# A change to a kernel

A Trainium2 kernel in raw Bass for eight cores. Each change is traced through the code before it is run; then its result is given, and at the end why.

## The inputs

From the reference program:

~~~python
D_MODEL = 1024
BATCH = 1
SEQ = 1024
DEPTH = 1
MEM_LEN = 256
HEAD_DIM = 64
POOL_WINDOWS = (2, 4, 8, 16)
POOL_GROUPS = len(POOL_WINDOWS)
POOL_WIDTH = D_MODEL // 4
POOL_CH = POOL_WIDTH // POOL_GROUPS
SB_WIDTH = D_MODEL // 2
SB_HEADS = SB_WIDTH // HEAD_DIM
MEM_HEADS = 4
MEM_WIDTH = D_MODEL // 4
MEM_HEAD_DIM = MEM_WIDTH // MEM_HEADS
MIX_WIDTH = POOL_WIDTH + SB_WIDTH + MEM_WIDTH
IN_SPLITS = (POOL_WIDTH, POOL_WIDTH, SB_WIDTH, SB_WIDTH, SB_WIDTH, SB_WIDTH, MEM_WIDTH, MEM_WIDTH)
IN_WIDTH = sum(IN_SPLITS)
Q_BLOCK = 128
EPS = 1e-6
DEPTH_2 = 2
N_A = DEPTH_2 // 2
N_B = DEPTH_2 - N_A
CONV_CH = D_MODEL
CONV_W = 3
N_HEADS = D_MODEL // HEAD_DIM
N_KV_HEADS = 4
GROUP = N_HEADS // N_KV_HEADS
WINDOW = 128
BLOCK = 128
ROT_DIM = HEAD_DIM // 4
ROPE_THETA = 500000.0
NEG_INF = -1e30
_drawn_inputs = setup_inputs
def setup_inputs(seed=0):
    out = dict(first_inputs(seed))
    for name, value in second_inputs(seed + 1).items():
        if name != "x":
            out[name + "_2"] = value
    return out
def setup_inputs(seed=0):
    import zlib
    import numpy as np
    out = dict(_drawn_inputs(seed))
    spreads = {}
    factors = {'norm_g': 3.92,
     'mem_norm_g': 8.0,
     'q_norm_g': 8.0,
     'k_norm_g': 8.0,
     'ln_a_2': 2.787,
     'ln_kv_2': 8.0,
     'k_norm_2': 8.0,
     'ln_b_2': 8.0,
     'q_norm_2': 8.0,
     'sinks_2': 64.0}
    for name, (base, spread) in spreads.items():
        noise = np.random.default_rng([zlib.crc32(name.encode()), seed]).standard_normal(out[name].shape)
        drawn = base * np.exp(spread * noise) if base else spread * noise
        out[name] = __import__('jax').numpy.asarray(drawn.astype(out[name].dtype))
    for name, factor in factors.items():
        out[name] = (out[name] * factor).astype(out[name].dtype)
    return out
~~~

## The kernel

This version passes the check below. Parts that the changes do not touch are left out, as marked.

~~~python
import numpy as np
import concourse.bass as bass
from concourse import mybir
from contextlib import ExitStack
F32 = mybir.dt.float32
F32R = mybir.dt.float32r
U32 = mybir.dt.uint32
ACT = mybir.ActivationFunctionType
ALU = mybir.AluOpType
AX = mybir.AxisListType.X
CORES = 8
P = 128
D = 1024
KC = D // P
S = 1024
HALF = 512
OWN = S // CORES
# ... lines 18 to 20 left out
T0 = S - W
WU = W + 16
U0 = S - WU
M = 256
EPS = 1e-6
PAIRS = 4
BLOCKS = S // P
UNITS = 4 * PAIRS
# ... lines 29 to 35 left out
B_K, B_Q, B_V = (0, 7, 12, 17), (1, 8, 13, 18), (2, 10, 15, 20)
# ... lines 37 to 58 left out
IN_ORDER = B_V + (B_K[0], B_Q[0]) + STAGE1 + tuple(range(B_OUT1, B_K2))
assert sorted(IN_ORDER) == list(range(B_K2))
def slot_of(b):
    if b in B_V:
        return B_V.index(b)
# ... lines 64 to 70 left out
for _n, _b in enumerate(IN_ORDER):
    _same = [a for a in IN_ORDER[:_n] if SLOT[a] == SLOT[_b]]
    SLOT_TURN[_b] = 1 + sum(a not in B_V for a in _same)
    SLOT_LAST[_b] = _same[-1] if _same else None
PLAIN = B_V + tuple(range(B_MEM, B_MEM + 4)) + tuple(range(B_OUT1, B_OUT1 + KC))
# ... lines 76 to 103 left out
for _p in range(PAIRS):
    BLOCK_USE.update({B_K[_p]: f"k{_p}1", B_Q[_p]: f"q{_p}", B_V[_p]: "v7", B_SG[_p]: f"sg{_p}"})
# ... lines 106 to 117 left out
V_G1, V_GM, V_GA, V_GKV, V_GB, V_CONV, V_PS, V_QG, V_KG, V_QG2, V_KG2, V_SINK, V_EPS, V_END = (
# ... lines 119 to 135 left out
def key_blocks(u):
    half = unit(u)[2]
    return [(c, 4 * (1 - half) + c // P - first_col(u) // P) for c in range(first_col(u), HALF, P)]
# ... lines 139 to 142 left out
def build(nc, xT, memT, wall, poolw, consts, vecs, gainq, cnt, win, rope, ropeq, out):
    ctx = ExitStack()
    with ctx:
# ... lines 146 to 148 left out
        xh, xl = at("xh", 0, [KC, S], F32R), at("xl", 32, [KC, S], F32R)
        xv, xw = at("xv", 0, [KC, S], F32), at("xw", 32, [KC, S], F32)
        whi, wraw, wlo, whf, raw = [], [], [], [], []
        values = []
        for name, kb, n in (("a", 64, EARLY), ("b", 112, LATE - EARLY), ("c", 145, 2), ("e", 164.25, 2)):
            split = at(f"weights_{name}", kb, [n, 2, KC, P], F32R)
            block_in = at(f"weights_in_{name}", kb, [n, 2, KC, P], F32)
            if name == "a":
                values = [split[:, :, 0], split[:, :, 1], block_in[:, :, 1], split.bitcast(F32)[:, :, 0]]
# ... lines 158 to 163 left out
        xin = at("xin", 96, [KC, S], F32)
        vst = at("vst", 96, [2 * PAIRS, BLOCKS, P], F32R)
        xs = at("xs", 96, [KC, W], F32)
        rbc, cst = at("rbc", 128, [S], F32), at("cst", 132, [C_END], F32)
        later, never = at("later", 135, [P], F32R), at("never", 135.5, [P], F32R)
        vec = at("vec", 136, [V_END], F32)
# ... lines 170 to 173 left out
        kraw = [at(f"kraw{n}", 139 + 4 * n, [S], F32) for n in range(3)]
# ... lines 175 to 177 left out
        mq = at("mq", 156, [2, 2, HALF], F32)
# ... lines 179 to 184 left out
        h_y, h_sel = at("h_y", 186.5, [PAIRS, 2], F32), at("h_sel", 186.5625, [16], F32)
        h_low, h_all = at("h_low", 147, [2 * PAIRS, 64], F32), at("h_all", 149, [2 * PAIRS, 64], F32)
# ... lines 187 to 192 left out
        vtok = at("vtok", 187, [BLOCKS, HALF], F32)
        vback = [at(f"vback{n}", kb, [4, HALF], F32) for n, kb in enumerate((143, 156))]
        acc = at("acc", 182.5, [S], F32)
        xsq = [at(f"xsq{n}", 156 + 4 * n, [S], F32) for n in range(2)]
        pw = xw[:, 6:8, 2 * M:2 * M + P]
        mt = [[xw[:, 2 * i + h, 0:2 * M].rearrange("p (a b) -> p a b", a=2) for h in range(2)] for i in range(MQBLOCKS)]
        mp = [xv[:, a, 0:HALF].rearrange("p (a b) -> p a b", a=4) for a in (2, 3, 4)]
# ... lines 200 to 213 left out
        wnr, identr = xh[:, 0, BAND:2 * BAND], xh[:, 1, BAND:BAND + P]
# ... lines 215 to 220 left out
        probs = [at(f"probs{n}", D2 + 12 + 4 * n, [2, HALF], F32) for n in range(2)]
# ... lines 222 to 228 left out
        ps = ctx.enter_context(nc.psum_tensor("ps", [P, 8, HALF], F32))
# ... lines 230 to 233 left out
        eps = vec[:, V_EPS:V_EPS + 1]
        sems = {}
        def sig(name):
            if name not in sems:
                sems[name] = ctx.enter_context(nc.semaphore(name))
            return sems[name]
# ... lines 240 to 246 left out
            marks[s] += 1
            assert marks[s] == marked(name)[1], name
            return sig(s), 1
        def wait(eng, name, v):
            if v > 0:
                eng.wait_ge(sig(name), v)
        def ready(eng, use):
            eng.wait_ge(sig(f"bank_ready{BANK[use]}"), TURN[use])
        def freed(ins, use):
            ins.then_inc(sig(f"bank_free{BANK[use]}"), 1)
        def bank(use, cols=slice(0, HALF), rows=slice(None)):
            return ps[rows, BANK[use], cols]
        def chain_of(eng, name):
            n = [0]
            def link(ins):
                n[0] += 1
                ins.then_inc(sig(name), 1)
                eng.wait_ge(sig(name), n[0])
            return link
        def block_used(eng, b):
            ready(eng, BLOCK_USE[b])
        def weight_hi(eng, copy, b):
            s = SLOT[b]
            eng.wait_ge(sig(f"w_in{s}"), 16 * SLOT_TURN[b])
            copy(whi[s][:, :, :], wraw[s][:, :, :]).then_inc(sig(f"w_hi{s}"), 1)
        block = ctx.enter_context(nc.Block())
        def emptied(eng, use):
            eng.wait_ge(sig(f"bank_free{BANK[use]}"), TURN[use])
        @block.sync
        def _(sy):
            def weights(b):
                if SLOT_LAST[b] is not None:
                    block_used(sy, SLOT_LAST[b])
                if b in (B_OUT1 + EARLY, B_OUT1 + EARLY + 1):
                    sy.wait_ge(sig("av_done"), 8 * (b - B_OUT1 - EARLY + 3))
                sy.dma_start(wraw[SLOT[b]][:, :, :].rearrange("p k m -> p (k m)"), wall[b])\
                    .then_inc(sig(f"w_in{SLOT[b]}"), 16)
            def pair(b):
                n, s = PAIRED.index(b), PAIR_SLOT[b]
                if n >= 8:
                    ready(sy, PAIR_USE[PAIRED[n - 8]])
                elif s < LATE:
                    block_used(sy, [a for a in IN_ORDER if SLOT[a] == s][-1])
                else:
                    sy.wait_ge(sig("cy_lo"), KC)
# ... lines 292 to 299 stand in the diff
                                 wall[B_V[p]][:, 2 * P * q:2 * P * q + 2 * P]).then_inc(sig(f"v_in{q}"), 16)
            def values_back(n):
                j = 2 * n
                dst = vback[n // 2][:, j % 4:j % 4 + 2, :]
                sy.wait_ge(sig("v_out"), j + 2)
                for a, z in ((1, 113), (113, P)):
                    sy.dma_start(dst[a:z], vtok[a - 1:z - 1, j:j + 2, :]).then_inc(sig(f"v_back{n}"), 16)
                if n:
                    sy.dma_start(dst[0:1], vtok[P - 1:P, j - 1:j + 1, :]).then_inc(sig(f"v_back{n}"), 16)
# ... lines 309 to 316 stand in the diff
            tokens(3)
            value_weights(2)
            tokens(4)
            tokens(5)
            value_weights(3)
            tokens(6)
            tokens(7)
            sy.dma_start(cst[:, :], consts[:, 0:C_END]).then_inc(sig("const_in"), 16)
            weights(B_K[0])
            weights(B_Q[0])
            sy.dma_start(pcnt[:, :, :], cnt).then_inc(sig("cnt_in"), 16)
            for n in range(3):
                values_back(n)
            for b in STAGE1[0:2]:
                weights(b)
            values_back(3)
            for n in range(4):
                sy.wait_ge(sig(f"v_back{n}"), 48)
            for h in range(2):
                sy.dma_start(mx[:, 4 * h:4 * h + 4, :], memT[:, 4 * h:4 * h + 4, :]).then_inc(sig(f"mem_in{h}"), 16)
            for b in STAGE1[2:17]:
                weights(b)
            sy.wait_ge(sig("pw_zero"), 1)
            for g in range(4):
                own = rows_of(g % 2)
                sy.dma_start(pw[own, g // 2, own], poolw[g]).then_inc(sig("pw_in"), 16)
            for b in STAGE1[17:]:
                weights(b)
            ready(sy, "hb")
            sy.wait_ge(sig("av_done"), 8 * 2)
            sy.dma_start(xs[:, :, :], xT[:, :, T0:]).then_inc(sig("xs_in"), 16)
            weights(B_OUT1)
            weights(B_OUT1 + 4)
            weights(B_OUT1 + 1)
            weights(B_OUT1 + 2)
            weights(B_OUT1 + 3)
            for b in range(B_OUT1 + 5, SPLIT):
                weights(b)
            sy.wait_ge(sig("cy_lo"), KC)
            sy.dma_start(rt[:, :, :], rope).then_inc(sig("rope_in"), 16)
            sy.dma_start(wn[:, :], win).then_inc(sig("win_in"), 16)
            sy.dma_start(qtab[:, 0:2 * ROT], ropeq).then_inc(sig("qtab_in"), 16)
            sy.dma_start(qtab[:, 2 * ROT:], gainq).then_inc(sig("qtab_in"), 16)
            for b in PAIRED:
                pair(b)
            for n in range(4):
                cols = slice(2 * P * n, 2 * P * n + 2 * P)
                sy.wait_ge(sig("out_ready"), n + 1)
                sy.dma_start(out[:, cols], x2t[:, cols]).then_inc(sig("out_done"), 16)
            sy.wait_ge(sig("out_done"), 16 * 4)
        @block.gpsimd
        def _(pool):
            link = chain_of(pool, "pool_chain")
            def weight_lo(b):
                s = SLOT[b]
                pool.wait_ge(sig(f"w_hi{s}"), HALVES_TURN[b])
                pool.tensor_tensor(wlo[s][:, :, :], wraw[s][:, :, :], whf[s][:, :, :],
                                   ALU.subtract).then_inc(sig(f"w_lo{s}"), 1)
# ... lines 375 to 394 left out
            def halo_gate():
                pool.wait_ge(sig("halo_y"), 1)
                gated(1 + PAIRS)
                first = ybuf[:, 2:2 + PAIRS, 0:CONV_HALO]
# ... lines 399 to 401 left out
            def window_mean(c, rows, sums):
                u = pu[rows, c, 16:]
                link(pool.tensor_tensor(sums[rows, 16:], sums[rows, 16:], pcnt[rows, c, :], ALU.mult))
                link(pool.tensor_tensor(u, sums[rows, 16:], u, ALU.subtract))
# ... lines 406 to 434 left out
            pool.memset(vback[0][0:1, 0, :], 0.0).then_inc(sig("v_first"), 1)
# ... lines 436 to 500 left out
        def _(sc):
            link = chain_of(sc, "act_chain")
            def copy_hi(b):
                weight_hi(sc, lambda o, i: sc.activation(o, i, ACT.Copy), b)
            def norm(dst, src, scale, done):
                link(sc.activation(dst, src, ACT.Ln, bias=eps, scale=scale))
                sc.activation(dst, dst, ACT.Exp, scale=-0.5).then_inc(sig(done), 1)
            def betas(u):
                c0 = first_col(u)
                sc.wait_ge(sig("z_ready"), u + 1)
                for h in range(2):
                    z = ps[:, Z_BANK + h, c0:]
                    sc.activation(z, z, ACT.Sigmoid, scale=-0.125).then_inc(sig("beta_ready"), 1)
            def weights_hi(u, h):
# ... lines 515 to 517 left out
                sc.activation(split_a[h][:, c0 // P:, 0, :], ps[:, TURN_BANK, c0:].rearrange("p (b q) -> p b q", q=P),
                              ACT.Copy).then_inc(sig("a_hi"), 1)
            def output_low(n):
                sc.wait_ge(sig("av_done"), 4 * (n + 1))
                wait(sc, "y_done", n)
                sc.activation(ylow[0:64, :, :], ps[64:128, VALUE_BANK, :].rearrange("d (h s q) -> d h s q", h=2, s=2)[:, :, 0],
                              ACT.Copy).then_inc(sig("y_low"), 1)
            def halo_betas(g, part):
                use, rows = f"h{g}{part}", slice(32 * g, 32 * g + 8)
                keys = slice(0, HALF) if part == "a" else slice(HALF, 3 * 256)
# ... lines 528 to 530 left out
                freed(sc.activation(h_m[rows, keys], z, ACT.Sigmoid, scale=-0.125), use)
# ... lines 532 to 535 left out
            def halo_hi():
                for use, first, count in (("ht0", 0, 4), ("ht1", 4, 2)):
                    ready(sc, use)
                    src, dst = halo_view(use, first, count)
                    sc.activation(dst(0), src, ACT.Copy).then_inc(sig("halo_a_hi"), 1)
            def halo_low():
                for n, use in enumerate(("ha", "hb")):
                    ready(sc, use)
                    sc.activation(h_low[0:32, 4 * n:4 * n + 4, :],
                                  bank(use, slice(0, HALF), slice(0, 32)).rearrange("r (n s d) -> r n s d", s=2, d=64)[:, :, 1],
                                  ACT.Copy).then_inc(sig("halo_low"), 1)
# ... lines 547 to 552 left out
            def memory_split(k):
# ... lines 554 to 559 left out
                sc.activation(mx[:, k, :], mx[:, k, :], ACT.Copy, scale=vec[:, V_GM + k:V_GM + k + 1])\
                    .then_inc(sig("mem_scaled"), 1)
            def memory_query_square(c):
                emptied(sc, f"mq{c}")
                sc.activation(mqr[:, c, :], ybuf[:, 6 + c, :], ACT.Square).then_inc(*mark(f"mq_sq{c}"))
            def memory_norms():
                sc.preload_act_table_set("natural_log_exp_and_others")
                for c in range(2):
                    ready(sc, f"qs{c}")
                    freed(sc.activation(mqr[:, c, :], bank(f"qs{c}", slice(0, W)), ACT.Ln, bias=eps, scale=1.0 / 64), f"qs{c}")
                ready(sc, "mtok")
                freed(sc.activation(rmt[:, :, :].rearrange("p a b -> p (a b)"), bank("mtok", slice(0, 4)), ACT.Ln, bias=eps,
                                    scale=1.0 / D), "mtok")
                sc.wait_ge(*marked("mk_sum"))
                link(sc.activation(mkr[:, :, :], mkr[:, :, :], ACT.Ln, scale=1.0 / 64))
                for use in ("qs0", "qs1", "mtok"):
                    emptied(sc, use)
                sc.activation(mqr, mqr, ACT.Exp, scale=-0.5).then_inc(*mark("mq_r"))
                sc.activation(rmt[:, :, :], rmt[:, :, :], ACT.Exp, scale=-0.5).then_inc(*mark("mv_r"))
                sc.activation(mkr[:, :, :], mkr[:, :, :], ACT.Exp, scale=-0.5).then_inc(*mark("mk_r"))
            def memory_key_square():
                sc.wait_ge(*marked("mk_raw"))
                sc.activation(mkr[:, :, :], km[:, :, :], ACT.Square).then_inc(*mark("mk_sq"))
            def memory_values_in():
                ready(sc, "mvturn")
                sc.wait_ge(*marked("mv_r"))
                for m in range(2):
                    ins = sc.activation(mvs[:, m, :], bank("mvturn", slice(M * m, M * m + M)), ACT.Copy,
                                        scale=rmt[:, m, 0:1])
                freed(ins, "mvturn")
                emptied(sc, "mvturn")
                sc.sem_inc(*mark("mv_in"))
            def memory_exp(i):
                for h in range(2):
                    sc.wait_ge(sig("m_max"), 2 * i + h + 1)
                    for g in range(2):
                        ins = sc.activation(mt[i][h][:, g, :], bank(f"S{i}{'ab'[h]}", slice(M * g, M * g + M)), ACT.Exp,
                                            bias=msm[:, i, 0, h, g:g + 1], accum_out=msm[:, i, 1, h, g:g + 1])
                    freed(ins, f"S{i}{'ab'[h]}")
            def memory_probs(g):
                ready(sc, f"T{g}")
                if g >= 3:
                    ready(sc, f"A{g - 3}")
                freed(sc.activation(mp[g % 3].rearrange("p a b -> p (a b)"), bank(f"T{g}"), ACT.Copy), f"T{g}")
            def value_weights_hi(q):
# ... lines 605 to 610 stand in the diff
                    .then_inc(sig("xh_hi"), 1)
            def tokens_square(k):
                if k >= 3:
                    sc.wait_ge(sig("sq_used"), k - 2)
                sc.activation(acc[:, :] if k == 0 else xsq[k % 2][:, :], xin[:, k, :], ACT.Square)\
                    .then_inc(sig("sq_ready"), 1)
            def values_out(j):
                ready(sc, f"v{j}")
                sc.activation(vtok[:, j, :], bank(f"v{j}"), ACT.Copy, scale=rtok[:, j, 0:1]).then_inc(sig("v_out"), 1)
            def values_hi(j):
                sc.wait_ge(sig("v_step"), j + 1)
                sc.activation(vst[:, :, j, 0:64], bank(f"v{j}").rearrange("p (n d) -> p n d", d=64),
                              ACT.Copy).then_inc(sig("v_hi"), 1)
            def token_norm(a):
                cols = slice(HALF * a, HALF * a + HALF)
                ready(sc, f"xnorm{a}")
                freed(sc.activation(rbc[:, cols], bank(f"xnorm{a}"), ACT.Ln, bias=eps, scale=1.0 / D), f"xnorm{a}")
                emptied(sc, f"xnorm{a}")
# ... lines 629 to 638 stand in the diff
            copy_hi(B_K[0])
            copy_hi(B_Q[0])
            ready(sc, "vtok")
            flat_r = rtok[:, :, :].rearrange("p j n -> p (j n)")
            freed(sc.activation(flat_r, bank("vtok", slice(0, 2 * BLOCKS)), ACT.Ln, bias=eps, scale=1.0 / D), "vtok")
            emptied(sc, "vtok")
            sc.activation(flat_r, flat_r, ACT.Exp, scale=-0.5).then_inc(sig("rtok_ready"), 1)
            sc.wait_ge(sig("rtok_ready"), 1)
            for j in range(6):
                values_out(j)
            values_hi(0)
            values_hi(1)
            values_out(6)
            for j in range(2, 6):
                values_hi(j)
            values_out(7)
            token_norm(0)
            token_norm(1)
            copy_hi(B_K[1])
            values_hi(6)
            copy_hi(B_Q[1])
            values_hi(7)
            betas(0)
            def beside(u, at):
                if (u, at) == (0, 0):
                    memory_split(0)
                    memory_split(1)
                if (u, at) == (0, 1):
                    memory_split(2)
                    memory_split(3)
                if (u, at) == (0, 2):
                    memory_split(4)
                    memory_split(5)
                    memory_split(6)
                    memory_split(7)
                if (u, at) == (2, 0):
                    copy_hi(B_K[2])
                if (u, at) == (2, 2):
                    copy_hi(B_Q[2])
                if (u, at) == (3, 0):
                    memory_key_square()
                if (u, at) == (3, 1):
                    halo_betas(0, "a")
                if (u, at) == (3, 2):
                    halo_betas(0, "b")
# ... lines 684 to 758 left out
            for c in range(KC):
                x1 = bank(f"o{c}", slice(0, W))
                sc.wait_ge(sig("x1_done"), c + 1)
                sc.activation(xl[:, c, X_H1_HI:X_H1_HI + W], x1, ACT.Copy, scale=vec[:, V_GA + c:V_GA + c + 1])
                sc.activation(xs[:, c, :], x1, ACT.Copy).then_inc(sig("x1_kept"), 1)
# ... lines 764 to 769 left out
            link(sc.activation(rbc[:, 0:W], bank("rnorm1", slice(0, W)), ACT.Ln, bias=eps, scale=1.0 / D))
            ins = sc.activation(rbc[:, 0:W], rbc[:, 0:W], ACT.Exp, scale=-0.5)
            freed(ins, "rnorm1")
            for c in range(KC):
# ... lines 774 to 778 left out
                sc.activation(xh[:, c, X_Y:X_Y + BAND], cy[:, c % 2], ACT.Copy).then_inc(sig("cy_hi"), 1)
            sc.preload_act_table_set("natural_log_exp_and_others")
            for c in range(KC):
# ... lines 782 to 784 left out
                sc.activation(h2[:, c, :], xs[:, c, CONV_HALO:], ACT.Copy, scale=vec[:, V_GKV + c:V_GKV + c + 1])\
# ... lines 786 to 788 left out
                sc.activation(h3[:, c, :], xs[:, c, W - OWN:], ACT.Copy, scale=vec[:, V_GB + c:V_GB + c + 1])\
                    .then_inc(sig("h3_done"), 1)
            ready(sc, "rnorm2")
            link(sc.activation(rbc[:, 0:BAND], bank("rnorm2", slice(0, BAND)), ACT.Ln, bias=eps, scale=1.0 / D))
            freed(sc.activation(rbc[:, 0:BAND], rbc[:, 0:BAND], ACT.Exp, scale=-0.5), "rnorm2")
            ready(sc, "rtok")
            freed(sc.activation(rown[:, :], bank("rtok", slice(0, 1)), ACT.Ln, bias=eps, scale=1.0 / D), "rtok")
            sc.wait_ge(sig(f"bank_free{BANK['rtok']}"), TURN["rtok"])
            sc.activation(rown[:, :], rown[:, :], ACT.Exp, scale=-0.5).then_inc(*mark("r_own"))
# ... lines 798 to 800 left out
            def own_read(dst, use):
                ready(sc, use)
                freed(sc.activation(dst, bank(use, slice(0, 2 * P)), ACT.Copy, scale=rown[:, 0:1]), use)
# ... lines 804 to 812 left out
            def query_norm(n):
                r = qnorm[:, KC * n:KC * n + KC]
                sc.wait_ge(*marked(f"q2_sum{n}"))
                link(sc.activation(r, r, ACT.Ln, bias=eps, scale=1.0 / 64))
                sc.activation(r, r, ACT.Exp, scale=-0.5).then_inc(*mark(f"q2_r{n}"))
            def query_in(n):
                ready(sc, f"qr{n}")
                freed(sc.activation(q2[:, 4 * n:4 * n + 4, :], bank(f"qr{n}").rearrange("p (c t) -> p c t", c=4), ACT.Copy),
# ... lines 821 to 830 left out
            link(sc.activation(flat(kt[:, :, :]), bank("kn"), ACT.Ln, bias=eps, scale=1.0 / 64))
            sc.activation(flat(kt[:, :, :]), flat(kt[:, :, :]), ACT.Exp, scale=-0.5).then_inc(*mark("k2_r"))
# ... lines 833 to 837 left out
            for h in range(2):
                own, oth = rows_of(h), rows_of(1 - h)
                ins = sc.activation(kd[oth, h:4:2, :], k2[own, :, :], ACT.Copy)
# ... lines 841 to 856 left out
            def band_copy(g):
# ... lines 858 to 860 left out
                freed(sc.activation(probs[g % 2][:, 0, :], bank(f"t{g}"), ACT.Copy), f"t{g}")
# ... lines 862 to 869 left out
            for h in range(2):
                ins = sc.activation(vs2[:, :, :, 64 * h:64 * h + 64].rearrange("p g b d -> p b g d"),
                                    bank("vturn").rearrange("p (b g d) -> p b g d", b=2, g=4), ACT.Copy)
# ... lines 873 to 890 left out
        def _(ve):
            link = chain_of(ve, "dve_chain")
            def weight_lo(b):
                s = SLOT[b]
                ve.wait_ge(sig(f"w_hi{s}"), HALVES_TURN[b])
                ve.tensor_tensor(wlo[s][:, :, :], wraw[s][:, :, :], whf[s][:, :, :], ALU.subtract)\
# ... lines 897 to 906 left out
            def halves(a):
                return slice(HALF * a, HALF * a + HALF)
            def products(u):
                c0 = first_col(u)
                for h in range(2):
# ... lines 912 to 919 left out
                    ve.tensor_tensor_scan(mq[:, u % 2, h, c0:][:, ::-1], z, cst[:, c0:HALF], start, ALU.mult, ALU.bypass)\
                        .then_inc(sig("product"), 1)
            def weights_low(u, h):
                c0 = first_col(u)
                ve.wait_ge(sig("a_hi"), 2 * u + h + 1)
                ve.tensor_tensor(split_a[h][:, c0 // P:, 1, :], ps[:, TURN_BANK, c0:].rearrange("p (b q) -> p b q", q=P),
                                 split_a[h].bitcast(F32)[:, c0 // P:, 0, :], ALU.subtract).then_inc(sig("a_split"), 1)
# ... lines 927 to 936 left out
            def key_read(p, a):
# ... lines 938 to 940 left out
                scaled(kraw[p % 3][:, halves(a)], f"k{p}{a}", rbc[:, halves(a)], HALF)
# ... lines 942 to 963 left out
            def halo_lo():
                for n, (use, first, count) in enumerate((("ht0", 0, 4), ("ht1", 4, 2))):
                    ve.wait_ge(sig("halo_a_hi"), n + 1)
                    t = bank(use, slice(0, P * count)).rearrange("p (b r) -> p b r", r=P)[:, :, 0:64]
                    part = [t_[:, first:first + count, s, :].rearrange("p b (g e) -> p b g e", g=2)
                            for t_, s in ((h_split, 1), (h_split.bitcast(F32), 0))]
                    freed(ve.tensor_tensor(part[0], t.rearrange("p b (g e) -> p b g e", g=2)[:, :, :, 0:8], part[1],
                                           ALU.subtract), use)
            def halo_sum():
                for n, use in enumerate(("ha", "hb")):
                    ve.wait_ge(sig("halo_low"), n + 1)
                    freed(ve.tensor_tensor(h_all[0:32, 4 * n:4 * n + 4, :],
                                           bank(use, slice(0, HALF), slice(0, 32))
# ... lines 977 to 1009 left out
                ve.sem_inc(*mark("mk_sum"))
            def memory_query_norm(c):
                ve.wait_ge(*marked("mq_r"))
                link(ve.scalar_tensor_tensor(ybuf[:, 6 + c, :], ybuf[:, 6 + c, :], vec[:, V_QG:V_QG + 1],
                                             mqr[:, c, :], ALU.mult, ALU.mult))
                ve.sem_inc(*mark(f"mq_norm{c}"))
            def memory_key_norm():
                ve.wait_ge(*marked("mk_r"))
                ve.scalar_tensor_tensor(km[:, :, :], km[:, :, :], vec[:, V_KG:V_KG + 1], mkr[:, :, :], ALU.mult, ALU.mult)\
                    .then_inc(*mark("mk_norm"))
            def pool_out(c):
                ready(ve, f"pm{c}")
                ve.wait_ge(sig("gate_done"), GATE_ORDER.index(c) + 1)
                ins = ve.scalar_tensor_tensor(ybuf[:, c, :], bank(f"pm{c}", slice(0, W)), vec[:, V_PS + c:V_PS + c + 1],
                                              ybuf[:, c, :], ALU.mult, ALU.mult)
                freed(ins, f"pm{c}")
            def memory_max(i):
                for h in range(2):
                    use = f"S{i}{'ab'[h]}"
                    ready(ve, use)
                    ve.tensor_reduce(msm[:, i, 0, h, :], bank(use).rearrange("p (a b) -> p a b", a=2), AX, ALU.max,
                                     negate=True).then_inc(sig("m_max"), 1)
            def memory_den(i):
                for h in range(2):
                    is_in(f"S{i}{'ab'[h]}")
                ve.reciprocal(msm[:, i, 2, :, :].rearrange("p a b -> p (a b)"),
                              msm[:, i, 1, :, :].rearrange("p a b -> p (a b)")).then_inc(sig("m_den"), 1)
            def memory_probs(g):
                ready(ve, f"T{g}")
                if g >= 3:
                    ready(ve, f"A{g - 3}")
                freed(ve.tensor_copy(mp[g % 3].rearrange("p a b -> p (a b)"), bank(f"T{g}")), f"T{g}")
            def memory_out(g):
                c, qb = divmod(g, MQBLOCKS)
                cols = (slice(W - OWN, W), slice(CONV_HALO, W - OWN), slice(0, CONV_HALO))[qb]
                n = cols.stop - cols.start
                ready(ve, f"A{g}")
                ve.wait_ge(sig("gate_done"), GATE_ORDER.index(6 + c) + 1)
                for h in range(2):
                    y = ybuf[rows_of(h), 6 + c, cols]
                    ins = ve.tensor_tensor(y, bank(f"A{g}", slice(P * h, P * h + n), rows_of(h)), y, ALU.mult)
                freed(ins, f"A{g}")
                if qb == MQBLOCKS - 1:
                    for a in range(MQBLOCKS):
                        is_in(f"A{g - a}")
# ... lines 1055 to 1067 stand in the diff
                    ve.wait_ge(sig("sq_used"), k - 1)
                ve.tensor_tensor(acc[:, :], acc[:, :], xsq[k % 2][:, :], ALU.add).then_inc(sig("sq_used"), 1)
            def values_step(j):
                y = bank(f"v{j}")
                if j == 0:
                    ve.wait_ge(sig("v_first"), 1)
                ve.wait_ge(sig(f"v_back{j // 2}"), 48)
                ve.wait_ge(sig("v_out"), j + 1)
                ve.scalar_tensor_tensor(y, y, rtok[:, j, 1:2], vback[j // 4][:, j % 4, :], ALU.mult, ALU.add).then_inc(sig("v_step"), 1)
            def values_lo(j):
                ve.wait_ge(sig("v_hi"), j + 1)
# ... lines 1079 to 1090 stand in the diff
            ve.wait_ge(sig("const_in"), 16)
            ve.tensor_copy(later[:, :], late)
            ve.tensor_copy(behind[:, 0, :], ones)
            ve.tensor_tensor(h_sel[0:32, :], ident[0:32, 0:16], ident[0:32, 16:32], ALU.add)
            ve.tensor_scalar(behind[:, 1, :], ident, 0.0, None, ALU.mult)
            ve.tensor_scalar(never[:, :], ident, -1e30, None, ALU.mult).then_inc(*mark("late_ready"))
            ve.tensor_scalar(hkey[:, :], ident, 0.0, None, ALU.mult).then_inc(sig("hkey_zero"), 1)
            ve.wait_ge(sig("hkey_zero"), 1)
            for r in (0, 32):
                ins = ve.tensor_copy(hkey[:, r:r + 8].rearrange("p (n t) -> p n t", t=CONV_HALO),
                                     late[:, P - CONV_HALO:].unsqueeze(1).broadcast_to((P, 4, CONV_HALO)))
            ins.then_inc(*mark("halo_key"))
            link(ve.tensor_scalar(vec[:, V_QG:V_QG + 1], vec[:, V_QG:V_QG + 1], 0.125, None, ALU.mult))
            link(ve.tensor_scalar(vec[:, V_QG2:V_QG2 + 1], vec[:, V_QG2:V_QG2 + 1], 0.125, None, ALU.mult))
            ve.sem_inc(*mark("acc_done"))
            ve.wait_ge(sig("hq_zero"), 2)
            ve.wait_ge(sig("rtok_ready"), 1)
            ve.tensor_scalar(rtok[:, 0:7, 1], rtok[:, 0:7, 0], -1.0, None, ALU.mult)
            link(ve.scalar_tensor_tensor(rtok[:, 7, 1:2], late[:, P - 1:], rtok[:, 7, 0:1], rtok[:, 7, 0:1], ALU.mult,
                                         ALU.subtract))
            values_step(0)
            for j in range(1, 6):
                values_step(j)
                values_lo(j - 1)
            values_lo(5)
            ve.wait_ge(sig("r_ready"), 1)
            key_read(0, 0)
            values_step(6)
            values_step(7)
            values_lo(6)
            values_lo(7)
            ve.wait_ge(sig("r_ready"), 2)
            key_read(0, 1)
            query_read(0)
            products(0)
            key_read(1, 0)
            def beside(u, at):
                if (u, at) == (0, 3):
                    key_read(1, 1)
                if (u, at) == (1, 1):
                    query_read(1)
                if (u, at) == (2, 0):
                    memory_key_read(0)
                if (u, at) == (2, 1):
                    memory_key_read(1)
# ... lines 1136 to 1234 left out
            for c in range(KC):
# ... lines 1236 to 1239 left out
                ve.scalar_tensor_tensor(xl[:, c, X_H1_LO:X_H1_LO + W], x1, vec[:, V_GA + c:V_GA + c + 1],
                                        xl.bitcast(F32)[:, c, X_H1_HI:X_H1_HI + W], ALU.mult, ALU.subtract)\
# ... lines 1242 to 1248 left out
            for c in range(KC):
                w = [vec[:, V_CONV + 3 * c + t:V_CONV + 3 * c + t + 1] for t in range(3)]
# ... lines 1251 to 1270 left out
                ve.tensor_tensor(xl[:, c, X_Y:X_Y + BAND], y, xh.bitcast(F32)[:, c, X_Y:X_Y + BAND], ALU.subtract)\
# ... lines 1272 to 1289 left out
            link(ve.tensor_scalar(nsink[:, :].rearrange("p (g h n) -> p g h n", g=4, h=2),
                                  vec[:, V_SINK:V_SINK + 16].rearrange("p (g n h) -> p g h n", g=4, n=2), -1.0, None,
# ... lines 1292 to 1304 left out
            ins = ve.scalar_tensor_tensor(k2[:, :, :], k2[:, :, :], vec[:, V_KG2:V_KG2 + 1], kt[:, :, :],
# ... lines 1306 to 1347 left out
            def sink_max(g):
# ... lines 1349 to 1355 left out
                ve.tensor_tensor(m[:, 2, :], m[:, 0, :], nsink[:, 4 * g:4 * g + 4], ALU.subtract)\
# ... lines 1357 to 1402 left out
        def _(pe):
# ... lines 1404 to 1424 left out
            def window(a, z):
                return (lambda k: xh[:, k, a:z]), (lambda k: xl[:, k, a:z])
# ... lines 1427 to 1429 left out
            def scores(u):
                p, q, half = unit(u)
                c0 = first_col(u)
                first = 0 if half else HALF
# ... lines 1434 to 1440 left out
                for h in range(2):
                    own = rows_of(h)
                    ins = pe.matmul(ps[:, Z_BANK + h, c0:], qraw[p % 3][own, own_queries(u)],
                                    kraw[p % 3][own, first:first + HALF - c0], start=True, stop=half == 1,
                                    skip_group_check=True)
                if half == 0:
                    for h in range(2):
                        ins = pe.matmul(ps[:, Z_BANK + h, HALF - P:], later[:, :], never[:, :], start=False, stop=True,
                                        skip_group_check=True)
                ins.then_inc(sig("z_ready"), 1)
            def turn(u, h):
# ... lines 1452 to 1456 left out
                for c in range(c0, HALF, P):
                    ins = pe.transpose(ps[:, TURN_BANK, c:c + P], mq[:, u % 2, h, c:c + P], ident)
                ins.then_inc(sig("a_turned"), 1)
            def attend(u, h):
# ... lines 1461 to 1469 left out
                for n, (c, j) in enumerate(key_blocks(u)):
                    ins = pe.matmul(ps[:, VALUE_BANK, 2 * P * h:2 * P * h + 2 * P], vst[:, 2 * p + h, j, :],
                                    split_a[h][:, c // P, :, :].rearrange("p s q -> p (s q)"),
                                    start=(half + h + n == 0), stop=(half == 1 and c == HALF - P), skip_group_check=True)
# ... lines 1474 to 1478 left out
            def halo_scores(g, part):
                use = f"h{g}{part}"
                open_bank(use)
                keys = slice(0, HALF) if part == "a" else slice(HALF, 3 * 256)
                dst = bank(use, slice(0, keys.stop - keys.start))
                if part == "a":
# ... lines 1485 to 1487 left out
                for n in range(2):
                    ins = pe.matmul(dst, hq[n][:, :], kraw[(2 * g + n) % 3][:, keys], start=(n == 0),
                                    stop=(n == 1 and part == "a"), skip_group_check=True)
                if part == "b":
# ... lines 1492 to 1502 left out
            def halo_values(n):
# ... lines 1504 to 1508 left out
                for j in range(BLOCKS):
                    a = (h_split[:, j, :, :] if j < 6 else behind[:, :, :]).rearrange("p s e -> p (s e)")
                    a = a if j < 6 else a[:, P - 16:P + 16]
                    ins = pe.matmul(bank(use, slice(0, HALF), slice(0, 32)), a, vst[:, 4 * n:4 * n + 4, j, :],
                                    start=(j == 0), stop=(j == BLOCKS - 1))
                filled(ins, use)
            def halo_own():
# ... lines 1516 to 1518 left out
                for p in range(PAIRS):
# ... lines 1520 to 1548 left out
            def memory_scores(i):
                pe.wait_ge(*marked("mk_norm"))
                uses = (f"S{i}a", f"S{i}b")
# ... lines 1552 to 1585 left out
            def keys(p, a, first=0, last=KC):
                project(B_K[p], f"k{p}{a}", *window(HALF * a, HALF * a + HALF), first, last)
            def own(b, use, first=0, last=KC, a=T0):
                project(b, use, *window(a, S), first, last)
# ... lines 1590 to 1603 left out
            def out1(c, first=0, last=KC):
                b, use = B_OUT1 + c, f"o{c}"
                s = SLOT[b]
                for n in range(first, last):
# ... lines 1608 to 1611 left out
                    if c == 0:
                        if k < 2:
                            emptied(pe, f"pm{k}")
                        elif k < 2 + PAIRS:
# ... lines 1616 to 1712 left out
                    halo_values(1)
                if here == (11, 3):
                    memory_scores(1)
                    own(B_PV[1], "pv1", 0, 3, U0)
                if here == (12, 1):
                    own(B_PV[1], "pv1", 3, 8, U0)
                if here == (12, 2):
                    halo_own()
                    memory_turn(0)
                    memory_scores(2)
                if here == (12, 3):
                    memory_turn(1)
                    own(B_MG[0], "mg0", 0, 5)
                if here == (13, 1):
                    own(B_MG[0], "mg0", 5)
                if here == (13, 2):
                    memory_turn(2)
                    own(B_MG[1], "mg1", 0, 5)
                if here == (13, 3):
                    own(B_MG[1], "mg1", 5)
                    memory_turn(3)
                    memory_values(0)
                    memory_values(1)
                if here == (14, 1):
                    own(B_SG[3], "sg3", 0, 6)
                if here == (14, 2):
                    own(B_SG[3], "sg3", 6)
                    memory_turn(4)
                    memory_turn(5)
                    memory_values(2)
                if here == (14, 3):
                    own(B_PG[0], "pg0", 0, 6)
                if here == (15, 1):
                    own(B_PG[0], "pg0", 6)
                    own(B_PG[1], "pg1", 0, 3)
                if here == (15, 2):
                    own(B_PG[1], "pg1", 3)
                    memory_values(3)
                if here == (15, 3):
                    memory_values(4)
                    memory_values(5)
                    pool_mix(0)
            def value_steps(j, use, part, k, start=False, stop=False):
                x, w = ((xh, 0), (xl, 0), (xh, 1))[part]
# ... lines 1757 to 1768 stand in the diff
            pe.wait_ge(sig("const_in"), 16)
            pe.wait_ge(sig("sq_used"), KC - 1)
            for j in range(BLOCKS):
                ins = pe.matmul(bank("vtok", slice(2 * j, 2 * j + 2)), acc[:, P * j:P * j + P], ones[:, 0:2],
                                start=(j == 0), stop=True, skip_group_check=True)
            filled(ins, "vtok")
            for j in (6, 7):
                open_bank(f"v{j}")
                for k in range(KC):
                    for part in range(3):
                        ins = value_steps(j, f"v{j}", part, k, k + part == 0, (k, part) == (KC - 1, 2))
                filled(ins, f"v{j}")
            for a in range(2):
                both(f"xnorm{a}", ones, acc[:, HALF * a:HALF * a + HALF], HALF)
            keys(0, 0)
            keys(0, 1)
            own(B_Q[0], "q0")
            keys(1, 0, 0, 2)
            scores(0)
            keys(1, 0, 2)
            keys(1, 1, 0, 2)
            for u in range(UNITS):
                turn(u, 0)
                if u + 1 < UNITS:
                    scores(u + 1)
                beside(u, 1)
                turn(u, 1)
                beside(u, 2)
                attend(u, 0)
                beside(u, 3)
                attend(u, 1)
            early = 4
            pe.wait_ge(sig("halo_mixed"), 1)
            pe.wait_ge(sig("product"), 2 * UNITS)
            out1(0, 0, early)
            pool_mix(1)
            out1(1, 0, early)
            pe.wait_ge(sig("a_split"), 2 * UNITS)
            out1(2, 0, early)
            pe.wait_ge(sig("y_done"), 2 * PAIRS)
            out1(3, 0, early)
            for c in range(4):
                out1(c, early, KC)
            for c in range(4, KC):
                out1(c)
            for c in range(KC):
                for m in range(4):
                    off = CONV_HALO * (m // 2)
                    b, use = B_CONV + 4 * c + m, f"c{c}{m}"
                    project(b, use, *parts(xl, X_H1_HI + off, X_H1_LO + off, W - off),
# ... lines 1819 to 1822 left out
            for c in range(KC):
                project(B_OUT2 + c, f"p{c}", lambda k: xh[:, k, X_Y:X_Y + BAND], lambda k: xl[:, k, X_Y:X_Y + BAND],
# ... lines 1825 to 1834 left out
            def own_pair(b, use, tokens, first=0, last=KC, gated=False):
                s, adds = PAIR_SLOT[b], use[0] == "f"
                for k in range(first, last):
# ... lines 1838 to 1843 left out
                    ins = pe.matmul(bank(use, slice(0, 2 * P)), tokens[:, k, :], raw[s][:, :, k, :],
# ... lines 1845 to 1921 left out
            both("kn", blkones, kt[:, :, :].rearrange("p a b -> p (a b)"), HALF)
            own_pair(B_Q2 + 2, "bq1", h3)
            pe.wait_ge(*marked("k2_norm"))
            both("kt", perm, k2[:, :, :].rearrange("p a b -> p (a b)"), HALF)
# ... lines 1926 to 1967 left out
def _core_tables(core):
# ... lines 1969 to 1985 left out
    turn = np.concatenate([np.cos(ang), np.cos(ang), -np.sin(ang), np.sin(ang)])[:, own].T
    return cnt, win, rope, turn.astype(np.float32)
# ... lines 1988 to 1992 left out
def kernel(**inputs):
# ... lines 1994 to 2000 left out
    wall = np.concatenate([w_in[order[:3]], _blocks(a["w_mem_kv"][0]), w_in[order[3:]], _blocks(a["w_out"][0]), conv,
                           _blocks(a["w_out_a_2"][0]), _blocks(a["w_kv_2"]), _blocks(a["w_in_b_2"][0]),
                           _blocks(a["w_out_b_2"][0])])
    assert wall.shape == (NBLK, P, D)
# ... lines 2005 to 2013 left out
    xp = np.concatenate([np.zeros((S - OWN, D), np.float32), a["x"][0]])
    shared = {"in_mem": a["mem"][0].T.reshape(KC, P, M).transpose(1, 0, 2), "in_w": wall,
# ... lines 2016 to 2019 left out
    for core in range(CORES):
        cnt, win, rope, turn = _core_tables(core)
        x = xp[OWN * core:OWN * core + S]
        maps.append({"in_x": np.ascontiguousarray(x.T.reshape(KC, P, S).transpose(1, 0, 2)), **shared,
                     "in_cnt": cnt, "in_win": win, "in_rope": rope, "in_rope_q": np.ascontiguousarray(turn)})
# ... lines 2025 to 2031 left out
~~~

## The check

Each version is built for the chip and then run in the instruction-level simulator with its race detector on. The run must end, and the outputs must be finite and agree with the reference within bounds. A version can fail by a data race, a semaphore race, a deadlock, NaN or inf, wrong values, a read of memory that it has not written, or a refusal by the build. The simulator fills memory that was never written with NaN and refuses most reads of bytes that still belong to an earlier tile.

## Change 1, to the kernel above

~~~diff
--- before.py
+++ after.py
@@ -292,8 +292,12 @@
                 for m in range(2):
                     sy.dma_start(raw[s][:, m, :, :].rearrange("p k m -> p (k m)"), wall[b + m])\
                         .then_inc(sig(f"pair_in{s}"), 16)
-            def tokens(k):
-                sy.dma_start(xin[:, k, :], xT[:, k, :]).then_inc(sig(f"x_in{k}"), 16)
+            def tokens(k, part=slice(0, S)):
+                done = "x_rest" if part.start else f"x_in{k}"
+                sy.dma_start(xin[:, k, part], xT[:, k, part]).then_inc(sig(done), 16)
+            def first_weights(k):
+                for p in range(PAIRS):
+                    sy.dma_start(values[2][:, p, k, :], wall[B_V[p]][:, P * k:P * k + P]).then_inc(sig(f"v_first{k}"), 16)
             def value_weights(q):
                 for p in range(PAIRS):
                     sy.dma_start(values[2][:, p, 2 * q:2 * q + 2, :].rearrange("p k m -> p (k m)"),
@@ -309,8 +313,10 @@
                 else:
                     sy.dma_start(dst[0:1, 1:2], vtok[P - 1:P, 0:1, :]).then_inc(sig(f"v_back{n}"), 16)
             sy.dma_start(vec[:, :], vecs).then_inc(sig("vec_in"), 16)
-            tokens(0)
-            value_weights(0)
+            tokens(0, slice(0, HALF))
+            first_weights(0)
+            tokens(0, slice(HALF, S))
+            first_weights(1)
             tokens(1)
             value_weights(1)
             tokens(2)
@@ -605,6 +611,13 @@
                 ks = slice(2 * q, 2 * q + 2)
                 sc.wait_ge(sig(f"v_in{q}"), 16 * PAIRS)
                 sc.activation(values[0][:, :, ks, :], values[2][:, :, ks, :], ACT.Copy).then_inc(sig("wv_hi"), 1)
+            def first_weights_hi(k):
+                sc.wait_ge(sig(f"v_first{k}"), 16 * PAIRS)
+                sc.activation(values[0][:, :, k, :], values[2][:, :, k, :], ACT.Copy).then_inc(sig("wv_hi"), 1)
+            def first_tokens_hi(a):
+                part = slice(HALF * a, HALF * a + HALF)
+                sc.wait_ge(sig("x_rest" if a else "x_in0"), 16)
+                sc.activation(xh[:, 0, part], xin[:, 0, part], ACT.Copy, scale=vec[:, V_G1:V_G1 + 1]).then_inc(sig("xh_hi"), 1)
             def tokens_hi(k):
                 sc.wait_ge(sig(f"x_in{k}"), 16)
                 sc.activation(xh[:, k, :], xin[:, k, :], ACT.Copy, scale=vec[:, V_G1 + k:V_G1 + k + 1])\
@@ -629,10 +642,13 @@
                 sc.activation(rbc[:, cols], rbc[:, cols], ACT.Exp, scale=-0.5).then_inc(sig("r_ready"), 1)
             sc.preload_act_table_set("natural_log_exp_and_others")
             sc.wait_ge(sig("vec_in"), 16)
+            first_tokens_hi(0)
+            first_weights_hi(0)
+            first_tokens_hi(1)
+            first_weights_hi(1)
             for k in range(KC):
-                tokens_hi(k)
-                if k == 0:
-                    value_weights_hi(0)
+                if k:
+                    tokens_hi(k)
                 tokens_square(k)
                 if k % 2 and k < KC - 1:
                     value_weights_hi(k // 2 + 1)
@@ -1055,13 +1071,17 @@
                     ve.sem_inc(sig("m_mixed"), 1)
             def value_weights_lo(q):
                 ks = slice(2 * q, 2 * q + 2)
-                ve.wait_ge(sig("wv_hi"), q + 1)
+                ve.wait_ge(sig("wv_hi"), q + 2)
                 ve.tensor_tensor(values[1][:, :, ks, :], values[2][:, :, ks, :], values[3][:, :, ks, :], ALU.subtract)\
                     .then_inc(sig("wv_lo"), 1)
-            def tokens_lo(k):
-                ve.wait_ge(sig("xh_hi"), k + 1)
-                ve.scalar_tensor_tensor(xl[:, k, :], xin[:, k, :], vec[:, V_G1 + k:V_G1 + k + 1], xh.bitcast(F32)[:, k, :],
-                                        ALU.mult, ALU.subtract).then_inc(sig("xh_lo"), 1)
+            def first_weights_lo(k):
+                ve.wait_ge(sig("wv_hi"), k + 1)
+                ve.tensor_tensor(values[1][:, :, k, :], values[2][:, :, k, :], values[3][:, :, k, :], ALU.subtract)\
+                    .then_inc(sig("wv_lo"), 1)
+            def tokens_lo(k, part=slice(0, S), turn=0):
+                ve.wait_ge(sig("xh_hi"), turn or k + 2)
+                ve.scalar_tensor_tensor(xl[:, k, part], xin[:, k, part], vec[:, V_G1 + k:V_G1 + k + 1],
+                                        xh.bitcast(F32)[:, k, part], ALU.mult, ALU.subtract).then_inc(sig("xh_lo"), 1)
             def tokens_sum(k):
                 ve.wait_ge(sig("sq_ready"), k + 1)
                 if k >= 2:
@@ -1079,12 +1099,13 @@
                 freed(ve.tensor_tensor(vst[:, :, j, 64:128], bank(f"v{j}").rearrange("p (n d) -> p n d", d=64),
                                        vst.bitcast(F32)[:, :, j, 0:64], ALU.subtract), f"v{j}")
             ve.wait_ge(sig("vec_in"), 16)
-            for k in range(KC):
+            tokens_lo(0, slice(0, HALF), 1)
+            first_weights_lo(0)
+            tokens_lo(0, slice(HALF, S), 2)
+            first_weights_lo(1)
+            for k in range(1, KC):
                 tokens_lo(k)
-                if k == 0:
-                    value_weights_lo(0)
-                else:
-                    tokens_sum(k)
+                tokens_sum(k)
                 if k % 2 and k < KC - 1:
                     value_weights_lo(k // 2 + 1)
             ve.wait_ge(sig("sq_used"), KC - 1)
@@ -1757,12 +1778,15 @@
                 return pe.matmul(bank(use), x[:, k, P * j:P * j + P], values[w][:, :, k, :], start=start, stop=stop)
             for k in range(KC):
                 for part in range(3):
+                    weights_turn = k + 1 if k < 2 else k // 2 + 2
                     if part == 0:
-                        pe.wait_ge(sig("wv_hi"), k // 2 + 1)
-                        pe.wait_ge(sig("xh_hi"), k + 1)
+                        pe.wait_ge(sig("wv_hi"), weights_turn)
+                        pe.wait_ge(sig("xh_hi"), k + 2 if k else 1)
                     else:
-                        pe.wait_ge(*((sig("xh_lo"), k + 1) if part == 1 else (sig("wv_lo"), k // 2 + 1)))
+                        pe.wait_ge(*((sig("xh_lo"), k + 2 if k else 1) if part == 1 else (sig("wv_lo"), weights_turn)))
                     for j in range(6):
+                        if k == 0 and j == 4 and part < 2:
+                            pe.wait_ge(sig(("xh_hi", "xh_lo")[part]), 2)
                         ins = value_steps(j, f"v{j}", part, k, k + part == 0, (k, part) == (KC - 1, 2))
                         if (k, part) == (KC - 1, 2):
                             filled(ins, f"v{j}")
~~~

### Trace

1. Hunks in order.
- Sync helpers: `tokens` gains `part` and picks semaphore `x_rest` or `x_in{k}`. New `first_weights(k)` loads one 128-column piece of each of four value blocks, on `v_first{k}`.
- Sync issue order: half of token chunk 0, weights 0, other half, weights 1. `value_weights(0)` goes.
- Scalar helpers: `first_weights_hi`, `first_tokens_hi`, incrementing `wv_hi` and `xh_hi`.
- Scalar order: four first calls, then the loop with `tokens_hi` skipped at k=0.
- Vector helpers: `first_weights_lo`, `tokens_lo` with `part` and `turn`; thresholds move by one.
- Vector order: four first calls, loop from 1.
- TensorE: `weights_turn`, thresholds, and an extra wait at j == 4 for k == 0.

2. DMA of tokens. `done = "x_rest" if part.start else f"x_in{k}"`. The default `slice(0, S)` has start 0, so chunks 1 to 7 still use `x_in1` to `x_in7`. `slice(0, 512)` gives `x_in0`; `slice(512, 1024)` gives `x_rest`. Each of these semaphores gets one DMA, 16 in all. The scalar waits are `sig("x_rest" if a else "x_in0"), 16`, so a=0 reads columns 0 to 511 after the first DMA and a=1 reads 512 to 1023 after the second. A DMA's full 16 means all its data has landed, as the Trainium skill's DMA page states, and no other printed DMA shares either semaphore.

3. DMA of weights. `wall[B_V[p]][:, P * k:P * k + P]` is [128, 128]; `wall` has shape [NBLK, P, D]. The destination `values[2][:, p, k, :]` comes from `block_in[:, :, 1]`, that is [128, n, 8, 128], and is [128, 128] too. Both are float32, 512 contiguous bytes per partition. For k=0 the source columns are 0 to 127, for k=1 128 to 255; together they equal what `value_weights(0)` loaded, columns 0 to 255. Rows 2 to 7 come from q = 1, 2, 3 as before.
Can the count be met early? Four DMAs each add 16 to `v_first{k}`, and the wait is `16 * PAIRS` = 64, the total. Nothing short of all four can reach it.

4. Names. Pool already has `sig("v_first")`, set by `pool.memset(vback[0][0:1, 0, :], 0.0)`. Do the new semaphores alias it? `sig` keys on the whole string; `v_first0` and `v_first1` are different keys and make separate semaphores. `ve.wait_ge(sig("v_first"), 1)` still sees only the memset. `v_in0` loses its only printed incrementer, and its printed waiter is `value_weights_hi(0)`, which is no longer called: `value_weights_hi(k // 2 + 1)` gives 1, 2, 3. Net printed growth is two semaphores; the full total cannot be formed from the printed lines.

5. `wv_hi` counts. Scalar issues weights 0 (value 1), weights 1 (value 2), then q=1 after k=1 (3), q=2 after k=3 (4), q=3 after k=5 (5). Vector `value_weights_lo(q)` waits q + 2: 3, 4, 5. `first_weights_lo(k)` waits k + 1: 1, 2. Each matches the copy that it subtracts.
TensorE: `weights_turn` is 1, 2 for k=0, 1; 3 for k=2, 3; 4 for 4, 5; 5 for 6, 7. Each names the increment that fills row k. `wv_lo` increments in the same order on Vector: 1, 2, 3, 4, 5. All increments of each semaphore come from one engine, whose queue the skill calls strict FIFO.

6. `xh_hi` and `xh_lo` counts. Scalar: half 0 is 1, half 1 is 2, then chunk k gives k + 2, ending at 9. Vector: `tokens_lo(0, first, 1)` and `tokens_lo(0, second, 2)` wait 1 and 2; chunk k waits `turn or k + 2`, that is 3 for k=1, 6 for k=4, 9 for k=7. `xh_lo` increments follow the same scheme, ending at 9. TensorE waits 1 at k=0 and k + 2 otherwise: 3, 6 and 9 on the same trips.

7. The half-chunk reads by TensorE. At k=0 part 0, j=0 to 3 read `xh[:, 0, 0:512]` in steps of 128, covered by `xh_hi` ≥ 1. At j=4 the read starts at 512, and `pe.wait_ge(sig(("xh_hi", "xh_lo")[part]), 2)` precedes it. j=5 ends at 768. Part 1 reads `xl` with hi weights; `xh_lo` ≥ 1, then 2 at j=4. Part 2 reads `xh` with lo weights: is its j=4 covered without a wait? `part < 2` omits one, but TensorE already passed `xh_hi` ≥ 2 in part 0, so the bytes are written; the low weights are covered by `wv_lo` ≥ 1. Tiles 6 and 7 come after the main loop has waited for 9.

8. Raw and low weights share bytes: the tensors `split` and `block_in`, of which they are the slices `[:, :, 1]`, both start at 64 KiB with one layout. So `first_weights_lo(0)` overwrites its own raw input element for element. Does anybody still need raw row 0? Scalar's copy of row 0 is the other reader, and `wv_hi` ≥ 1 fires on its completion. Row 1 is a disjoint range, and its DMA into row 1 may still be flying while row 0 is subtracted; no byte is common. For row 1, `wv_hi` ≥ 2 implies that scalar waited `v_first1` ≥ 64.
Is the [:, :, k, :] operand limited to landed blocks? It takes all n slots. Block a spans from 64 KiB at 8 KiB each, while `xs` at 96 and block b at 112 fit n = 4, as does the 512-wide moving operand in one bank. The line defining `EARLY` is left out, but the matmul into `bank(use)`, 512 columns, fixes n·128 = 512, so n = 4 = `PAIRS`.

9. Squares. `tokens_square(0)` reads all of `xin[:, 0, :]` on the scalar engine. Was the second half awaited? `first_tokens_hi(1)` waited `x_rest` on the same queue before it. `tokens_sum` on Vector still runs for k = 1 to 7, after `tokens_lo(k)`; `sq_ready` ≥ 2 at k=1 covers both `acc` and `xsq[1]`. `sq_used` thresholds are untouched, seven increments, and `KC - 1` waits still fit.

10. Progress. Sync issues the first eleven DMAs without any wait. Scalar's order is tokens a, weights 0, tokens b, weights 1; Vector's order is the same; TensorE's needs are `wv_hi` 1, `xh_hi` 1, `xh_hi` 2, `xh_lo` 1, `xh_lo` 2, `wv_lo` 1. Vector and scalar need nothing from TensorE there: `tokens_square(3)` needs `sq_used` ≥ 1, which `tokens_sum(1)` gives, and that needs only `sq_ready` ≥ 2. No cycle.

11. Operand legality. The new scalar copies have 3-D or 2-D SBUF patterns starting at partition 0. Vector takes `xin` and `xh.bitcast(F32)` from the same partitions, so the two-quadrant hazard does not arise. `vec[:, V_G1:V_G1 + 1]` is the k=0 scale, loaded before `vec_in` ≥ 16 on both engines. PSUM starts remain `k + part == 0`, once per bank for v0 to v5, since the loop nest is unchanged.

12. Later reuse of `xin`. `vst` sits on 96 to 128 KiB too. `values_hi` waits `v_step`, which Vector raises only after its last `tokens_lo`; scalar's squares precede on its own queue and are consumed through `sq_ready` before `v_step`. Whether left-out lines wait on `xh_hi`, `xh_lo`, `wv_hi` or `wv_lo` with the old totals is not visible; nothing printed does.

13. Weighing. No printed threshold, range or order fails. The riskiest new access is the TensorE read of `xh` and `xl` at j=4 for k=0, closed by `if k == 0 and j == 4 and part < 2` with its wait for 2. The residue is only an unseen old-count waiter. The version is forecast to pass.

Verdict before the run: it passes the check (chance of passing: 91 in 100).

### Result

The version passed the check. It also gave the right result on a Trainium2 chip.

## Why change 1 passed

A near version failed with a semaphore race:

~~~text
SemaphoreRace: Activation (I-642) waits for semaphore $101 x_in0 >= 16, which can be met by SP (I-144) (incremented it to 16) and also by SP (I-149) (incremented it to 32): on hardware the wait may pass after either.
~~~

From that version to this one:

~~~diff
--- before.py
+++ after.py
@@ -294,5 +294,6 @@
                         .then_inc(sig(f"pair_in{s}"), 16)
             def tokens(k, part=slice(0, S)):
-                sy.dma_start(xin[:, k, part], xT[:, k, part]).then_inc(sig(f"x_in{k}"), 16)
+                done = "x_rest" if part.start else f"x_in{k}"
+                sy.dma_start(xin[:, k, part], xT[:, k, part]).then_inc(sig(done), 16)
             def first_weights(k):
                 for p in range(PAIRS):
@@ -616,5 +617,5 @@
             def first_tokens_hi(a):
                 part = slice(HALF * a, HALF * a + HALF)
-                sc.wait_ge(sig("x_in0"), 32 if a else 16)
+                sc.wait_ge(sig("x_rest" if a else "x_in0"), 16)
                 sc.activation(xh[:, 0, part], xin[:, 0, part], ACT.Copy, scale=vec[:, V_G1:V_G1 + 1]).then_inc(sig("xh_hi"), 1)
             def tokens_hi(k):
~~~

The place most likely to break is the split of token chunk 0 into two DMAs that `sy` issues with no wait between them. The first half counts on `x_in0`, the second on its own semaphore, by `done = "x_rest" if part.start else f"x_in{k}"`. Scalar waits `sig("x_rest" if a else "x_in0"), 16`, so each wait can be met by one DMA only, and 16 means that this half has landed.

The near version put both halves on `x_in0` and waited 16, then 32. Its message names the Activation wait `x_in0 >= 16` and two SP increments, to 16 and to 32. With both in flight, early completions of the second half could fill the count while part of the first was missing. The Trainium skill's DMA page gives this rule: two DMAs in flight that share one semaphore can satisfy a wait for the first before it has landed, so each in-flight slot needs its own. The message reports the same ambiguity.

The four DMAs on each `v_first{k}` do share a semaphore safely: the only wait is for their total, `16 * PAIRS` = 64. The half-chunk matmuls are held by the wait for 2 at `j == 4`. The version passed in the simulator and also on the chip; the near version's behaviour on a chip is not run.

The trace in hindsight. Step 2 decided it: one DMA per semaphore and a wait for its full 16, which is exactly what the near version lacked. Step 3 closed the same question for the weights, where the wait is for all 64. The recounts agree: `wv_hi` ends at 5, `xh_hi` and `xh_lo` at 9, and three new semaphores less `v_in0` make two. Step 8 worked around the left-out `EARLY` through the 512-column matmul. Steps 12 and 13 left open an unseen waiter on the old counts; the simulator and chip passes show no sign of one. The trace ranked the `j == 4` read as riskiest, though the near version broke at the DMA count covered in step 2.

To carry over. When one DMA is split into several that are in flight together, check that each wait for only a part has a semaphore of its own; sharing one is safe where the only wait is for the full total.
